# A change to a kernel

A Trainium2 kernel in raw Bass. Each change is traced through the code before it is run; then its result is given, and at the end why.

## The inputs

From the reference program:

~~~python
D_MODEL = 1024
BATCH = 1
SEQ = 512
DEPTH = 2
GRID_W = 64
CTX_LEN = 256
D_SSM = 512
D_FNET = 512
SSM_GROUP = 16
N_SSM_GROUPS = D_SSM // SSM_GROUP
STATE = 64
N_FNET_HEADS = 4
FNET_HEAD = D_FNET // N_FNET_HEADS
D_FF = 2816
N_MOD = 9
EPS = 1e-6
DT_MIN = 1e-3
DT_MAX = 1e-1
POS_BASE = 10000.0
kernel_name = "hybrid_s5_fnet_macaron_adaln_block"
_drawn_inputs = setup_inputs
def setup_inputs(seed: int = 0) -> dict:
    key = jax.random.key(seed)
    ks = jax.random.split(key, 24)
    f32 = jnp.float32
    D = D_MODEL
    G, P, H = N_SSM_GROUPS, STATE, SSM_GROUP
    nrm = lambda k, shape, s: jax.random.normal(k, shape, f32) * s
    n_idx = jnp.arange(P, dtype=f32)
    return {
        "x": nrm(ks[0], (BATCH, SEQ, D), 1.0),
        "c": nrm(ks[1], (BATCH, D), 1.0),
        "ctx": nrm(ks[2], (BATCH, CTX_LEN, D), 1.0),
        "c_ctx": nrm(ks[3], (D,), 1.0),
        "w_ada": nrm(ks[4], (DEPTH, D, N_MOD * D), 0.5 * D ** -0.5),
        "b_ada": nrm(ks[5], (DEPTH, N_MOD * D), 0.01),
        "norm_g": 1.0 + nrm(ks[6], (DEPTH, 6, D), 0.02),
        "ffn1_gu": nrm(ks[7], (DEPTH, D, 2 * D_FF), D ** -0.5),
        "ffn1_down": nrm(ks[8], (DEPTH, D_FF, D), D_FF ** -0.5),
        "ffn2_gu": nrm(ks[9], (DEPTH, D, 2 * D_FF), D ** -0.5),
        "ffn2_down": nrm(ks[10], (DEPTH, D_FF, D), D_FF ** -0.5),
        "w_in": nrm(ks[11], (DEPTH, D, D_SSM + D_FNET), D ** -0.5),
        "w_out": nrm(ks[12], (DEPTH, D_SSM + D_FNET, D), (D_SSM + D_FNET) ** -0.5),
        "ssm_lam_re": -0.5 + nrm(ks[13], (DEPTH, 2, G, P), 0.01),
        "ssm_lam_im": math.pi * n_idx + nrm(ks[14], (DEPTH, 2, G, P), 0.01),
        "ssm_log_dt": jax.random.uniform(ks[15], (DEPTH, 2, G), f32, math.log(DT_MIN), math.log(DT_MAX)),
        "ssm_b_re": nrm(ks[16], (DEPTH, 2, G, P, H), (2 * H) ** -0.5),
        "ssm_b_im": nrm(ks[17], (DEPTH, 2, G, P, H), (2 * H) ** -0.5),
        "ssm_c_re": nrm(ks[18], (DEPTH, 2, G, H, P), 2 ** -0.5),
        "ssm_c_im": nrm(ks[19], (DEPTH, 2, G, H, P), 2 ** -0.5),
        "ssm_d": nrm(ks[20], (DEPTH, D_SSM), 1.0),
        "w_glu": nrm(ks[21], (DEPTH, D_SSM, D_SSM), D_SSM ** -0.5),
        "w_fmix": nrm(ks[22], (DEPTH, N_FNET_HEADS, FNET_HEAD, FNET_HEAD), FNET_HEAD ** -0.5),
    }
def setup_inputs(seed=0):
    import zlib
    import numpy as np
    out = dict(_drawn_inputs(seed))
    spreads = {}
    factors = {'b_ada': 3.746, 'norm_g': 4.388, 'ssm_lam_re': 8.0}
    for name, (base, spread) in spreads.items():
        noise = np.random.default_rng([zlib.crc32(name.encode()), seed]).standard_normal(out[name].shape)
        drawn = base * np.exp(spread * noise) if base else spread * noise
        out[name] = __import__('jax').numpy.asarray(drawn.astype(out[name].dtype))
    for name, factor in factors.items():
        out[name] = (out[name] * factor).astype(out[name].dtype)
    return out
~~~

## The kernel

This version passes the check below. Parts that the changes do not touch are left out, as marked.

~~~python
import math
from contextlib import ExitStack
import numpy as np
import concourse.bass as bass
from concourse import mybir
DEPTH, D, SEQ, CTX = 2, 1024, 512, 256
TOK = SEQ + CTX
FF = 2816
KC = D // 128
FC = FF // 128
NMOD = 9
EPS = 1e-6
GRID_W = 64
DS = 512
HC = DS // 128
GH = 16
NST = 64
T8 = 8
NCH = TOK // T8
CCH = CTX // T8
NPAIR = 16
LD = 2 * NPAIR
QP = NPAIR // HC
QT = 2 * QP
QG = 2 * QP
STRIP = (2 * T8 - 1) * GH
NPIV = 7
RAW_SLOTS, SPLIT_SLOTS = 4, 3
# ... lines 29 to 39 left out
def build(nc, x, c, ctx_in, c_ctx, w_ada, b_ada, norm_g, ffn1_gu, ffn1_down, ffn2_gu, ffn2_down, w_in, w_out,
# ... lines 41 to 45 left out
    def sb(name, shape, kb, dt=f32):
        return nc.alloc_sbuf_tensor_at(name, shape, dt, offset=BASE + int(kb * K))
    def sem(name):
        return stack.enter_context(nc.semaphore(name))
    def scratch(name, shape):
        return nc.dram_tensor(name, shape, f32, kind="Internal").ap()
# ... lines 52 to 102 left out
    CTr = sb("CTr", [128, LD, GH], 122)
    CTi = sb("CTi", [128, LD, GH], 124)
    BbR = sb("BbR", [128, LD, GH], 126)
    BbI = sb("BbI", [128, LD, GH], 128)
    crow = sb("crow", [128, 2, 4, 128], 130)
    V = sb("V", [128, 2, QT, 128], 130)
    brow = sb("brow", [128, 2, LD, GH], 138)
    gt = sb("gt", [128, 2, QT, 128], 138)
    W = sb("W", [128, 2, QT, 128], 146)
# ... lines 112 to 114 left out
    UP = sb("UP", [128, HC, T8, NCH], 170)
    VTm = sb("VTm", [128, 2, QT, 128], 182)
    strip = sb("strip", [16, QG, STRIP], 190)
    EG = sb("EG", [128, 2, QT, NCH], 198)
    et = sb("et", [128, 2, QT, 32], 204)
    pt = sb("pt", [128, 4, LD], 204)
    piv = sb("piv", [128, NPIV, 2, LD], 206)
    seqC = sb("seqC", [128, 4, SEQ], 24)
    ctxCS = sb("ctxCS", [128, 2, 2, CTX], 32)
    seqS = sb("seqS", [128, 4, SEQ], 48)
    CW = sb("CW", [128, HC, 2, 128], 56)
# ... lines 126 to 144 stand in the diff
    sg2 = sb("sg2", [128, 2, TOK], 186)
    ostage = sb("ostage", [128, 4, D], 24)
    ps = stack.enter_context(nc.psum_tensor("ps", [128, 8, 512], f32))
    W_d = scratch("W_d", [DEPTH, HC, 128, 2 * QT * 128])
    VT_d = scratch("VT_d", [DEPTH, HC, 128, 2 * QT * 128])
    E_d = scratch("E_d", [DEPTH, HC, 128, 2 * QT * NCH])
    strip_d = scratch("strip_d", [DEPTH, HC, 16, QG * STRIP])
    u_d = scratch("u_d", [DEPTH, HC, 128, TOK])
    y_d = scratch("y_d", [DEPTH, HC, 128, QG * NCH])
    raw_ready = [sem(f"raw_ready{i}") for i in range(RAW_SLOTS)]
    w_hi = sem("w_hi")
    w_lo = sem("w_lo")
    w_used = sem("w_used")
    dve_chain, act_chain, pool_chain = sem("dve_chain"), sem("act_chain"), sem("pool_chain")
    counts = {"dve": 0, "act": 0, "pool": 0}
    def dlink(dve, ins):
        counts["dve"] += 1
        ins.then_inc(dve_chain, 1)
    def dsync(dve):
        dve.wait_ge(dve_chain, counts["dve"])
# ... lines 165 to 169 left out
    def plink(pool, ins):
        counts["pool"] += 1
        ins.then_inc(pool_chain, 1)
        pool.wait_ge(pool_chain, counts["pool"])
# ... lines 174 to 179 left out
    NPH = FC // 2
    BODIES = (NPH - 1) // 2
    ROWS = 16 * (2 + 2 * 16)
    SET_A = 16 * (2 + T8)
    SET_C = 16 * (1 + T8)
    FFN_COUNTS = {"down_ready": (KC - 1) * NPH, "gate_read": FC, "up_read": FC, "down_read": KC * (NPH + 1),
                  "mid_hi": FC, "mid_lo": FC}
# ... lines 187 to 193 stand in the diff
    gate_read = sem("gate_read")
    up_read = sem("up_read")
    down_read = sem("down_read")
    mid_hi = sem("mid_hi")
    mid_lo = sem("mid_lo")
    sq_y = sem("sq_y")
# ... lines 200 to 225 left out
    e_store = sem("e_store")
    u_store = sem("u_store")
# ... lines 228 to 230 left out
    cw = sem("cw")
    pq_ps = sem("pq_ps")
    pq = sem("pq")
    f_ps = sem("f_ps")
    f_hi = sem("f_hi")
    f_lo = sem("f_lo")
# ... lines 237 to 243 stand in the diff
    y_back = sem("y_back")
    y_sum = sem("y_sum")
    gelu = sem("gelu")
    g_hi = sem("g_hi")
    g_lo = sem("g_lo")
    glu_ps = sem("glu_ps")
# ... lines 250 to 254 left out
    set_a = [sem("set_a0"), sem("set_a1")]
    set_c = [sem("set_c0"), sem("set_c1")]
# ... lines 257 to 265 left out
        F.tag, F.layer, F.tok0, F.ride0, F.base = tag, layer, tok0, ride0, unit
# ... lines 267 to 273 left out
        N.layer, N.k, N.tok0, N.weight = layer, k, tok0, weight
# ... lines 275 to 277 left out
        N.layer, N.k, N.tok0 = layer, k, tok0
# ... lines 279 to 281 left out
        M = Section("mix", MIX_COUNTS)
        M.tag, M.layer, M.base = tag, layer, unit
        unit += 8 + 2 + 8
        M.late = [unit + 2]
        M.tok0 = CTX if layer == DEPTH - 1 else 0
        M.c0 = M.tok0 // T8
# ... lines 288 to 311 left out
    def halves(tok0):
        return [(CTX, SEQ)] if tok0 else [(0, TOK // 2), (TOK // 2, TOK // 2)]
# ... lines 314 to 317 left out
    def load_unit(sp, i, r, F_base, src):
        n = F_base + i
        if n >= RAW_SLOTS:
            sp.wait_ge(w_lo, n - RAW_SLOTS + 1 + 12 * r)
        dst = raw[:, n % RAW_SLOTS, :]
        if len(src.shape) == 3:
            dst = dst.rearrange("p (k c) -> p k c", k=src.shape[1])
        sp.dma_start(dst, src).then_inc(raw_ready[n % RAW_SLOTS], 16)
    def split_hi(act, n, r=0):
# ... lines 327 to 329 left out
        if n >= SPLIT_SLOTS:
            act.wait_ge(w_used, n - SPLIT_SLOTS + 1 + 12 * r)
        nc.scalar.activation(wH[:, n % SPLIT_SLOTS, :], raw[:, n % RAW_SLOTS, :], ACT.Copy).then_inc(w_hi, 1)
    def split_lo(dve, n, r=0):
# ... lines 334 to 336 left out
        nc.vector.tensor_tensor(wL[:, n % SPLIT_SLOTS, :], raw[:, n % RAW_SLOTS, :],
                                wH[:, n % SPLIT_SLOTS, :].bitcast(f32), ALU.subtract).then_inc(w_lo, 1)
    def three(pairs, dst, first, last):
        n = 0
        for wh, wl, xh, xl in pairs:
            for a, b in ((wh, xh), (wh, xl), (wl, xh)):
                ins = nc.tensor.matmul(dst, a, b, start=first and n == 0, stop=last and n == 3 * len(pairs) - 1)
                n += 1
        return ins
    def project(tok0, slot, wpairs, xh, xl, shift=0):
        for i, (t0, w) in enumerate(halves(tok0)):
            t0 -= shift
            ins = three([(a, b, xh[:, k, t0:t0 + w], xl[:, k, t0:t0 + w]) for k, (a, b) in enumerate(wpairs)],
                        ps[:, 2 * slot + i, 0:w], True, True)
        return ins
    def wtile(n, cols=128):
        s = n % SPLIT_SLOTS
        return (wH[:, s, :].rearrange("p (k c) -> p k c", c=cols), wL[:, s, :].rearrange("p (k c) -> p k c", c=cols))
    def first_groups(pe, base, count, pre):
        pe.wait_ge(w_lo, base + count)
        for k in range(KC):
            pe.wait_ge(h_lo, KC * pre.nth + k + 1)
            for u in range(count):
                wh, wl = wtile(base + u)
# ... lines 361 to 363 left out
                if k == KC - 1:
                    ins.then_inc(w_used, 1)
# ... lines 366 to 381 left out
    def ada_dma(pool, R, r, layer, ride_in_layer):
        if R >= 2:
            pool.wait_ge(ada_used, R - 1 + 4 * r)
        src = w_ada[layer].rearrange("(k p) n -> p k n", p=128)
        pool.dma_start(adaW[:, R % 2, :, :],
                       src[:, :, bass.ds(ride_in_layer * (RIDE * 128), RIDE * 128)]).then_inc(ada_ready[R % 2], 16)
# ... lines 388 to 406 left out
    def ada_turn(pe, R, r, bank, col):
        pe.wait_ge(ada_rows, R + 1 + 4 * r)
        nc.tensor.transpose(ps[:, bank, col:col + 128], modrow[:], ident[:]).then_inc(ada_turned, 1)
# ... lines 410 to 423 left out
    def ffn_tensor(pe, F, pre):
        def gate_up(i, r, j, later, ride, units=(0, 1)):
            for u in units:
# ... lines 427 to 436 left out
                pe.wait_ge(w_lo, n + 1 + 12 * r)
                wh, wl = wtile(n)
                project(F.tok0, 2 * j + u, [(wh[:, k, :], wl[:, k, :]) for k in range(KC)], hH, hL)\
                    .then_inc(w_used, 1)
        def down(i, r, p, last):
            n = F.base + i
            pe.wait_ge(w_lo, n + 2 + 12 * r)
# ... lines 444 to 459 left out
            ins.then_inc(w_used, 2)
# ... lines 461 to 478 left out
    def ffn_scalar(act, F, N):
        def gate(i, r, f, ride):
            act.wait_ge(w_used, F.base + i + 1 + 12 * r)
# ... lines 482 to 489 left out
        def up(i, r, f):
            act.wait_ge(up_read, F.n0["up_read"] + f + 1 + 4 * r)
            nc.scalar.activation(midH[:, f % 4, F.tok0:TOK], midF[:, f % 2, F.tok0:TOK], ACT.Copy).then_inc(mid_hi, 1)
# ... lines 493 to 509 left out
    def ffn_vector(dve, F):
        for m in range(KC):
            nc.vector.memset(yT[:, m, F.tok0:TOK], 0.0).then_inc(down_read, 1)
        def up(i, r, f):
            dve.wait_ge(w_used, F.base + i + 1 + 12 * r)
# ... lines 515 to 522 left out
            nc.vector.tensor_tensor(midL[:, f % 4, F.tok0:TOK], midF[:, f % 2, F.tok0:TOK],
                                    midH[:, f % 4, F.tok0:TOK].bitcast(f32), ALU.subtract).then_inc(mid_lo, 1)
        def down(i, r, p):
            for m in range(KC):
                if m < KC - 1:
                    dve.wait_ge(down_ready, F.n0["down_ready"] + 7 * p + m + 1 + 14 * r)
                else:
                    dve.wait_ge(w_used, F.base + i + 2 + 12 * r)
                dve.wait_ge(down_read, F.n0["down_read"] + 8 * p + m + 1 + 16 * r)
                nc.vector.tensor_tensor(sb_pair(yT[:, m, :], F.tok0), ps_pair(m % 4, F.tok0),
                                        sb_pair(yT[:, m, :], F.tok0), ALU.add).then_inc(down_read, 1)
# ... lines 534 to 585 left out
    def spread_matmuls(pe, bank_ctx, bank_lat, tok0):
        for b in range(tok0 // 128, TOK // 128):
            bank, col = (bank_ctx, b * 128) if b < 2 else (bank_lat, b * 128 - CTX)
# ... lines 589 to 603 left out
    def root(act, bank, tok0, nth, ready, done):
        b = tok0 // 128
        act.wait_ge(ready, nth + 1)
        nc.scalar.activation(sumsq[:, b:6], ps[:, bank, b:6], ACT.Sqrt, bias=ones[:, 1:2], scale=1.0 / D).then_inc(done, 1)
# ... lines 608 to 619 left out
        for t0, t1, v in token_segments(N.tok0):
# ... lines 621 to 689 left out
    def quarter_scratch(t, layer, q, n):
        return t[layer, q].rearrange("p (a t c) -> p a t c", a=2, t=QT, c=n)
    def mix_sync(sp, M, pre):
# ... lines 693 to 700 left out
        sp.wait_ge(w_used, M.base)
        for i, (bt, ct) in enumerate(((b_re, c_re), (b_im, c_im))):
            sp.dma_start(brow[:, i], bt[l].rearrange("d (q g) p h -> (g p) (d q) h", g=2)).then_inc(rows, 16)
            cv = ct[l].rearrange("d (a b g) h p -> b h (d a) g p", a=2, b=8, g=2)
            for b in range(8):
                for g in range(2):
                    sp.dma_start(crow[b * GH:(b + 1) * GH, i, :, g * NST:(g + 1) * NST], cv[b, :, :, g, :])\
# ... lines 708 to 711 left out
        sp.dma_start(fmixW[:], w_fmix[l].rearrange("n p d -> p n d")).then_inc(fmix_in, 16)
        sp.dma_start(headDft[:], dft_head).then_inc(fmix_in, 16)
        for i in range(RAW_SLOTS + 2, 12):
            load_unit(sp, i, 0, M.base, units[i])
        sp.wait_ge(w_used, M.base + 8)
        sp.dma_start(seqC[:], dft_lat[0]).then_inc(dft, 16)
# ... lines 718 to 764 stand in the diff
        tt = nc.gpsimd.tensor_tensor
        plink(pool, nc.gpsimd.tensor_copy(piv[:, 0, 0, :], P8R[:, l * LD:(l + 1) * LD]))
        plink(pool, nc.gpsimd.tensor_copy(piv[:, 0, 1, :], P8I[:, l * LD:(l + 1) * LD]))
        for i in range(NPIV - 1):
            a, b, na, nb = piv[:, i, 0, :], piv[:, i, 1, :], piv[:, i + 1, 0, :], piv[:, i + 1, 1, :]
            plink(pool, tt(pt[:, 0], a, a, ALU.mult))
            plink(pool, tt(pt[:, 1], b, b, ALU.mult))
            plink(pool, tt(pt[:, 2], pt[:, 0], pt[:, 1], ALU.subtract))
            plink(pool, tt(pt[:, 0], a, b, ALU.mult))
            plink(pool, tt(pt[:, 3], pt[:, 0], pt[:, 0], ALU.add))
            plink(pool, tt(pt[:, 0], pt[:, 2], pt[:, 2], ALU.mult))
            plink(pool, tt(pt[:, 1], pt[:, 3], pt[:, 3], ALU.mult))
            plink(pool, tt(pt[:, 0], pt[:, 0], pt[:, 1], ALU.add))
            plink(pool, nc.gpsimd.tensor_scalar(pt[:, 0], pt[:, 0], -0.5, 1.5, ALU.mult, ALU.add))
            plink(pool, tt(na, pt[:, 2], pt[:, 0], ALU.mult))
            plink(pool, tt(nb, pt[:, 3], pt[:, 0], ALU.mult))
# ... lines 781 to 805 stand in the diff
        for i in range(2):
            for a in range(4):
                ins = nc.tensor.transpose(ps[:, 4 + i, a * 128:(a + 1) * 128], crow[:, i, a, :], ident[:])
        ins.then_inc(ct_ps, 1)
        first_groups(pe, M.base, 2, pre)
        def proj(m):
            pe.wait_ge(proj_read, M.n0["proj_read"] + m - 1)
            pe.wait_ge(w_lo, M.base + m + 1)
            wh, wl = wtile(M.base + m)
            project(tok0 if m >= HC else 0, m % 2, [(wh[:, k, :], wl[:, k, :]) for k in range(KC)], hH, hL)\
                .then_inc(w_used, 1)
        def matrices(q):
# ... lines 818 to 822 left out
            for a in range(2):
                for t in range(QT):
                    bank, col = 4 + 2 * a + t // 4, (t % 4) * 128
                    ins = nc.tensor.transpose(ps[:, bank, col:col + 128], V[:, a, t, :], ident[:])
# ... lines 827 to 829 left out
            for g2 in range(2):
                rows = slice(g2 * NST, (g2 + 1) * NST)
                for p in range(QP):
                    bank, col = 4 + 2 * g2 + p // 2, (p % 2) * STRIP
                    fwd, bwd = q * QP + p, NPAIR + q * QP + p
                    parts = [(col + T8 * GH, col + STRIP, [(BbR, fwd, W[rows, 0, p, 0:112]), (BbI, fwd, W[rows, 1, p, 0:112])]),
                             (col, col + 112, [(BbR, bwd, W[rows, 0, QP + p, 16:128]), (BbI, bwd, W[rows, 1, QP + p, 16:128])]),
                             (col + 112, col + 128, [(BbR, fwd, CTr[rows, fwd, :]), (BbI, fwd, CTi[rows, fwd, :]),
# ... lines 838 to 850 left out
        for n in range(HC):
            for a in range(2):
                col = (n % 2) * 256 + a * 128
                ins = nc.tensor.matmul(ps[:, n // 2, col:col + 128], headDft[:, a, :], fmixW[:, n, :], start=True, stop=True)
# ... lines 855 to 858 left out
        def channels(n):
            if n:
                pe.wait_ge(pq, M.n0["pq"] + n)
            for b in range(b0, 6):
                i = b - b0
                ins = nc.tensor.matmul(ps[:, 2 + i // 2, (i % 2) * 256:(i % 2) * 256 + 256],
                                       XF[:, n, b * 128:(b + 1) * 128], CW[:, n].rearrange("p a d -> p (a d)"),
                                       start=True, stop=True)
            ins.then_inc(pq_ps, 1)
        def tokens(n):
            pe.wait_ge(pq, M.n0["pq"] + n + 1)
            if n == 0:
                pe.wait_ge(dft, M.n0["dft"] + 48)
            if n >= 2:
                pe.wait_ge(f_lo, M.n0["f_lo"] + n - 1)
            bl, bc = (5, 6) if n % 2 == 0 else (7, 0)
            for v, bank, w, blocks in ((LAT, bl, SEQ, range(2, 6)), (CTXV, bc, CTX, range(b0, 2))):
                todo = [(b, a) for b in blocks for a in range(2)]
                for k, (b, a) in enumerate(todo):
                    if v == LAT:
                        rhs = (seqC, seqS)[a][:, b - 2, :]
                    else:
# ... lines 881 to 910 stand in the diff
                rows = slice(g2 * NST, (g2 + 1) * NST)
# ... lines 912 to 936 stand in the diff
                pe.wait_ge(o_read, M.n0["o_read"] + m - 3)
            n = M.base + 10 + m
            pe.wait_ge(w_lo, n + 1)
            wh, wl = wtile(n)
            project(tok0, m % 4, [(wh[:, k, :], wl[:, k, :]) for k in range(KC)], hH, hL).then_inc(w_used, 1)
    def mix_scalar(act, M, N):
        l, tok0, c0 = M.layer, M.tok0, M.c0
        T = TOK - tok0
        act.wait_ge(ct_ps, M.n0["ct_ps"] + 1)
        nc.scalar.activation(CTr[:].rearrange("p t h -> p (t h)"), ps[:, 4, :], ACT.Copy)
        nc.scalar.activation(CTi[:].rearrange("p t h -> p (t h)"), ps[:, 5, :], ACT.Copy, scale=-1.0)\
            .then_inc(ct, 1)
        def proj(m):
            act.wait_ge(w_used, M.base + m + 1)
            if m < HC:
                half = NCH // 2
                for h in range(2):
                    ins = nc.scalar.activation(UP[:, m, :, h * half:(h + 1) * half].rearrange("p t c -> p c t"),
                                               ps[:, 2 * (m % 2) + h, 0:TOK // 2].rearrange("p (c t) -> p c t", t=T8),
                                               ACT.Copy)
                ins.then_inc(proj_read, 1)
                act.wait_ge(proj_read, M.n0["proj_read"] + m + 1)
                act.dma_start(u_d[l, m].rearrange("p (t c) -> p t c", t=T8), UP[:, m]).then_inc(u_store, 16)
            else:
                nc.scalar.activation(sb_pair(XF[:, m - HC, :], tok0), ps_pair(m % 2, tok0), ACT.Copy)\
                    .then_inc(proj_read, 1)
            split_hi(act, M.base + m + 3)
        for q in range(HC):
# ... lines 965 to 969 left out
            nc.scalar.activation(VTm[:].rearrange("p a t c -> p (a t c)"), ps[:, 4:8, :].rearrange("p b c -> p (b c)"),
                                 ACT.Copy).then_inc(vt, 1)
            act.wait_ge(vt, M.n0["vt"] + q + 1)
            act.dma_start(quarter_scratch(VT_d, l, q, 128), VTm[:]).then_inc(gen_store, 16)
            act.wait_ge(w_made, M.n0["w_made"] + q + 1)
            act.dma_start(quarter_scratch(W_d, l, q, 128), W[:]).then_inc(gen_store, 16)
            act.wait_ge(tz_ps, M.n0["tz_ps"] + q + 1)
            for g2 in range(2):
                for a in range(2):
                    g0 = 4 * a + g2
                    ins = nc.scalar.activation(strip[:, g0:g0 + 3:2, :],
                                               ps[0:GH, 4 + 2 * g2 + a, 0:2 * STRIP].rearrange("p (b c) -> p b c", b=2),
                                               ACT.Copy)
            ins.then_inc(strip_taken, 1)
            act.wait_ge(strip_taken, M.n0["strip_taken"] + q + 1)
            act.dma_start(strip_d[l, q].rearrange("p (g c) -> p g c", g=QG), strip[:]).then_inc(gen_store, 16)
        act.wait_ge(cw_ps, M.n0["cw_ps"] + 1)
        nc.scalar.activation(CW[:].rearrange("p n a d -> p (n a d)"), ps[:, 0:2, :].rearrange("p b c -> p (b c)"),
                             ACT.Copy).then_inc(cw, 1)
# ... lines 989 to 991 left out
        for n in range(HC):
            act.wait_ge(f_ps, M.n0["f_ps"] + n + 1)
            for t0, t1, v in token_segments(tok0):
                ins = nc.scalar.activation(hH[:, HC + n, t0:t1], fbanks(n)[v], ACT.Copy)
            ins.then_inc(f_hi, 1)
        def take_y(q):
# ... lines 998 to 1021 stand in the diff
            else:
                act.wait_ge(w_used, M.base + 9 + m // 2)
            if m >= 2:
                act.wait_ge(gated, M.n0["gated"] + m - 1)
            dst = sg2[:, m % 2, 0:T]
            if not tok0:
                dst = dst.rearrange("p (h w) -> p h w", h=2)
            nc.scalar.activation(dst, ps_pair(m, tok0), ACT.Sigmoid).then_inc(sig, 1)
        def cat(m):
            act.wait_ge(gated, M.n0["gated"] + m + 1)
            nc.scalar.activation(by_chunk(hH, m, tok0), zt[:, m % 2, 0:T].rearrange("p (t c) -> p t c", t=T8), ACT.Copy)\
# ... lines 1033 to 1044 left out
    def by_chunk(t, m, tok0):
        return t[:, m, tok0:TOK].rearrange("p (c t) -> p t c", t=T8)
    def mix_vector(dve, M, pre):
        l, tok0, c0 = M.layer, M.tok0, M.c0
        T = TOK - tok0
        tt, stt = nc.vector.tensor_tensor, nc.vector.scalar_tensor_tensor
        L0 = l * LD
        dve.wait_ge(rows, M.n0["rows"] + ROWS)
        fr, fi = (x[:, L0:L0 + LD].unsqueeze(2).broadcast_to([128, LD, GH]) for x in (cfR, cfI))
# ... lines 1054 to 1069 left out
        def state_in(q):
# ... lines 1071 to 1073 left out
            for d, (k0, k1) in enumerate(((T8 - 1, 0), (0, T8 - 1))):
                t0 = d * NPAIR + q * QP
                br, bi = four(BbR, t0), four(BbI, t0)
                pr, pi = powers(LkR, k0, k1, t0), powers(LkI, k0, k1, t0)
# ... lines 1078 to 1087 left out
        def state_out(q):
# ... lines 1089 to 1092 left out
            for d, (k0, k1) in enumerate(((1, T8), (T8, 1))):
                t0 = d * NPAIR + q * QP
                cr, ci = four(CTr, t0), four(CTi, t0)
                pr, pi = powers(LkR, k0, k1, t0), powers(LkI, k0, k1, t0)
                for x, y, o, op in ((cr, ci, 0, ALU.add), (ci, cr, 1, ALU.subtract)):
                    dsync(dve)
                    dlink(dve, tt(tiles(gt, 0, d), x, pr, ALU.mult))
                    dlink(dve, tt(tiles(gt, 1, d), y, pi, ALU.mult))
                    dsync(dve)
# ... lines 1102 to 1104 left out
                    else:
                        dlink(dve, ins)
# ... lines 1107 to 1111 left out
        dve.wait_ge(u_store, M.n0["u_store"] + 16 * HC)
        nb = 6 - tok0 // 128
        def channels(n):
            dve.wait_ge(pq_ps, M.n0["pq_ps"] + n + 1)
            if n >= 2:
                dve.wait_ge(f_ps, M.n0["f_ps"] + n - 1)
            nc.vector.tensor_copy(PQ[:, n % 2, 6 - nb:6].rearrange("p b a d -> p (b a d)"),
                                  ps[:, 2:2 + nb // 2, :].rearrange("p b c -> p (b c)")).then_inc(pq, 1)
        def fourier_rest(n):
            bl, bc = (5, 6) if n % 2 == 0 else (7, 0)
            dve.wait_ge(f_hi, M.n0["f_hi"] + n + 1)
            for t0, t1, v in token_segments(tok0):
# ... lines 1124 to 1135 stand in the diff
                dve.wait_ge(states, M.n0["states"] + q)
            if q == 0:
# ... lines 1138 to 1146 stand in the diff
                    ins = tt(o[:, ts, j0:j1], src[a], e, ALU.mult)
                    last = d == 1 and j0 == CCH and o is zd
                    if last:
                        ins.then_inc(b_read, 1)
                    else:
                        dlink(dve, ins)
            dsync(dve)
            dve.wait_ge(b_read, M.n0["b_read"] + q + 1)
            dlink(dve, tt(za[:], za[:], zb[:], ALU.add))
            dlink(dve, tt(zc[:], zc[:], zd[:], ALU.subtract))
            dsync(dve)
            for t in range(QT):
# ... lines 1159 to 1198 stand in the diff
                dve.wait_ge(cat_hi, M.n0["cat_hi"] + m - 1)
                dve.wait_ge(cat_lo, M.n0["cat_lo"] + m - 1)
            tt(zt[:, m % 2, 0:T], G[:, m, 0:T], sg2[:, m % 2, 0:T], ALU.mult).then_inc(gated, 1)
        def cat_rest(m):
            dve.wait_ge(cat_hi, M.n0["cat_hi"] + m + 1)
            tt(by_chunk(hL, m, tok0), zt[:, m % 2, 0:T].rearrange("p (t c) -> p t c", t=T8),
               by_chunk(hH, m, tok0).bitcast(f32), ALU.subtract).then_inc(cat_lo, 1)
# ... lines 1206 to 1212 left out
        for m in range(KC):
            dve.wait_ge(w_used, M.base + 11 + m)
# ... lines 1215 to 1243 left out
    def start_tensor(pe):
# ... lines 1245 to 1255 left out
        for m in range(KC):
# ... lines 1257 to 1259 left out
            for b in range(6):
                bank, col = (2 * (m % 2), b * 128) if b < 2 else (2 * (m % 2) + 1, b * 128 - CTX)
# ... lines 1262 to 1274 left out
    def start_scalar(act):
# ... lines 1276 to 1278 left out
        nc.scalar.activation(lamT[:].rearrange("p a c -> p (a c)"), ps[:, 6, 0:256], ACT.Copy).then_inc(s_lam, 1)
        nc.scalar.activation(gT[:], ps[:, 6, 256:352], ACT.Copy).then_inc(s_parT, 1)
        nc.scalar.activation(adaB[:].rearrange("p (l m) -> p l m", l=DEPTH),
                             ps[:, 7, 0:256].rearrange("p (l m) -> p l m", l=DEPTH)[:, :, 0:72], ACT.Copy).then_inc(s_parT, 1)
        nc.scalar.activation(skipD[:], ps[:, 6, 400:408], ACT.Copy).then_inc(s_parT, 1)
# ... lines 1284 to 1287 left out
        nc.scalar.activation(r8[:], lamT[:, 1, 0:64], ACT.Exp, scale=float(T8)).then_inc(s_trig, 1)
# ... lines 1289 to 1291 left out
        for m in range(KC):
            act.wait_ge(s_xps, m + 1)
            nc.scalar.activation(xT[:, m, 0:CTX], ps[:, 2 * (m % 2), 0:CTX], ACT.Copy).then_inc(s_xctx, 1)
# ... lines 1295 to 1300 left out
    def start_vector(dve):
        tt, ts_, stt = nc.vector.tensor_tensor, nc.vector.tensor_scalar, nc.vector.scalar_tensor_tensor
        dve.wait_ge(s_exp, 1)
        tt(prow[:, 5, :].rearrange("p (g s) -> p g s", g=2), prow[:, 0, :].rearrange("p (g s) -> p g s", g=2),
           pdt[:, 2:4].unsqueeze(2).broadcast_to([128, 2, NST]), ALU.mult).then_inc(s_dt, 1)
# ... lines 1306 to 1316 left out
        for m in range(KC):
# ... lines 1318 to 1325 left out
            tt(xT[:, m, CTX:TOK].rearrange("p (r c) -> p r c", c=GRID_W),
               ps[:, 2 * (m % 2) + 1, 0:SEQ].rearrange("p (r c) -> p r c", c=GRID_W), pos, ALU.add).then_inc(s_xlat, 1)
        dve.wait_ge(s_trig, 4)
        mag, sn, sh, cs = lt[:, 0, :], lt[:, 3, :], lt[:, 4, :], lt[:, 5, :]
        t0, t1, t2, t3 = (lt[:, 6 + i, :] for i in range(4))
# ... lines 1331 to 1371 left out
    def end_tensor(pe, N):
        wait_x(pe, N, POOL_CHUNKS[-1])
        wait_x(pe, N, DVE_CHUNKS[-1])
        for b in range(4):
            if b >= 2:
                pe.wait_ge(s_ocp, b - 1)
            for m in range(KC):
                bank = 4 + 2 * (b % 2) + m // 4
# ... lines 1380 to 1382 left out
    def end_scalar(act, N):
        for b in range(4):
            act.wait_ge(s_ops, b + 1)
            bank = 4 + 2 * (b % 2)
            nc.scalar.activation(ostage[:, b, :], ps[:, bank:bank + 2, :].rearrange("p b c -> p (b c)"), ACT.Copy)\
                .then_inc(s_ocp, 1)
    def end_sync(sp):
# ... lines 1390 to 1393 left out
        for M in (M0, M1):
            sp.wait_ge(u_store, M.n0["u_store"] + 16 * HC)
            sp.wait_ge(gen_store, M.n0["gen_store"] + 48 * HC)
            sp.wait_ge(e_store, M.n0["e_store"] + 16 * HC)
            sp.wait_ge(y_store, M.n0["y_store"] + 16 * HC)
# ... lines 1399 to 1470 left out
def kernel(**inputs):
# ... lines 1472 to 1476 left out
    for name in _INS + list(tables):
        a = np.ascontiguousarray(inputs[name]) if name in _INS else tables[name]
        arrays[f"in_{name}_dram"] = a
        args.append(nc.dram_tensor(f"in_{name}_dram", a.shape, mybir.dt.from_np(a.dtype), kind="ExternalInput").ap())
    args.append(nc.dram_tensor("out_0_dram", (1, SEQ, D), f32, kind="ExternalOutput").ap())
# ... lines 1482 to 1484 left out
~~~

## The check

Each version is built for the chip and then run in the instruction-level simulator with its race detector on. The run must end, and the outputs must be finite and agree with the reference within bounds. A version can fail by a data race, a semaphore race, a deadlock, NaN or inf, wrong values, a read of memory that it has not written, or a refusal by the build. The simulator fills memory that was never written with NaN and refuses most reads of bytes that still belong to an earlier tile.

## Change 1, to the kernel above

~~~diff
--- before.py
+++ after.py
@@ -126,19 +126,17 @@
     PQ = sb("PQ", [128, 2, 6, 2, 128], 170)
     UP2 = sb("UP2", [128, HC, T8, NCH], 24)
     G = sb("G", [128, HC, TOK], 48)
-    Ws, VTs, Tz, Es = [], [], [], []
-    for s in range(2):
-        o = 122 + 26 * s
-        Ws.append(sb(f"Ws{s}", [128, 2, QT, 128], o))
-        VTs.append(sb(f"VTs{s}", [128, 2, QT, 128], o + 8))
-        Tz.append(sb(f"Tz{s}", [128, QG, 128], o + 16))
-        Es.append(sb(f"Es{s}", [128, 2, QT, NCH], o + 20))
-    UC = sb("UC", [128, 2, QG, NCH], 174)
-    za, zb, zc, zd = (sb(n, [128, QT, NCH], 180 + 3 * i) for i, n in enumerate(["za", "zb", "zc", "zd"]))
-    SR = sb("SR", [128, QT, NCH], 192)
-    SI = sb("SI", [128, QT, NCH], 195)
-    YC = sb("YC", [128, QG, NCH], 198)
-    YP = sb("YP", [128, TOK], 201)
+    Ws = [sb("Ws0", [128, 2, QT, 128], 122), sb("Ws1", [128, 2, QT, 128], 162)]
+    VTs = [sb("VTs0", [128, 2, QT, 128], 130), sb("VTs1", [128, 2, QT, 128], 154)]
+    Tz = [sb("Tz0", [128, QG, 128], 138), sb("Tz1", [128, QG, 128], 176)]
+    Es = [sb("Es0", [128, 2, QT, NCH], 142), sb("Es1", [128, 2, QT, NCH], 148)]
+    UC = [sb(f"UC{q}", [128, QG, NCH], kb) for q, kb in enumerate((204, 170, 173, 57))]
+    zp = sb("zp", [128, QT, NCH], 180)
+    za, zb, zc, zd = (sb(n, [128, QT, NCH], 183 + 3 * i) for i, n in enumerate(["za", "zb", "zc", "zd"]))
+    SR = sb("SR", [128, QT, NCH], 195)
+    SI = sb("SI", [128, QT, NCH], 198)
+    YC = sb("YC", [128, QG, NCH], 201)
+    YP = sb("YP", [128, TOK], 204)
     gH = sb("gH", [128, HC, TOK], 122, f32r)
     gL = sb("gL", [128, HC, TOK], 134, f32r)
     zt = sb("zt", [128, 2, TOK], 180)
@@ -187,7 +185,7 @@
     MIX_COUNTS = {"proj_read": 8, "rows": ROWS, "fmix_in": 32, "ct_ps": 1, "ct": 1, "v_made": HC, "w_made": HC, "vt_ps": HC, "vt": HC,
                   "tz_ps": HC, "strip_taken": HC, "e_store": 16 * HC, "u_store": 16 * HC, "gen_store": 48 * HC, "dft": 48,
                   "cw_ps": 1, "cw": 1, "pq_ps": HC, "pq": HC, "f_ps": HC, "f_hi": HC, "f_lo": HC, "u_back": 16,
-                  "b_ps": HC, "b_read": HC, "states": HC, "y_ps": HC, "y_taken": HC, "y_store": 16 * HC, "y_back": 16 * QG * HC,
+                  "b_ps": HC, "b_read": HC, "scanned": HC, "states": HC, "states_im": HC - 1, "y_ps": HC, "y_taken": HC, "y_store": 16 * HC, "y_back": 16 * QG * HC,
                   "y_sum": HC, "gelu": HC, "g_hi": HC, "g_lo": HC, "glu_ps": 2, "sig": HC, "gated": HC, "cat_hi": HC,
                   "cat_lo": HC, "o_read": 8, "set_a": 2 * SET_A, "set_c": 2 * SET_C}
     down_ready = sem("down_ready")
@@ -237,7 +235,9 @@
     u_back = sem("u_back")
     b_ps = sem("b_ps")
     b_read = sem("b_read")
+    scanned = sem("scanned")
     states = sem("states")
+    states_im = sem("states_im")
     y_ps = sem("y_ps")
     y_taken = sem("y_taken")
     y_store = sem("y_store")
@@ -718,47 +718,57 @@
         sp.dma_start(seqS[:], dft_lat[1]).then_inc(dft, 16)
         sp.dma_start(ctxCS[:], dft_ctx).then_inc(dft, 16)
         sp.wait_ge(gen_store, M.n0["gen_store"] + 16 * 3 * HC)
+        sp.wait_ge(u_store, M.n0["u_store"] + 16 * HC)
         sp.wait_ge(e_store, M.n0["e_store"] + 16 * HC)
-        def load_set(q):
-            s = q % 2
-            sp.dma_start(VTs[s][:], quarter_scratch(VT_d, l, q, 128)).then_inc(set_a[s], 16)
-            sp.dma_start(Es[s][:], quarter_scratch(E_d, l, q, NCH)).then_inc(set_a[s], 16)
-            sp.dma_start(Ws[s][:], quarter_scratch(W_d, l, q, 128)).then_inc(set_c[s], 16)
+        def load_states(q):
+            sp.dma_start(VTs[q % 2][:], quarter_scratch(VT_d, l, q, 128)).then_inc(set_a[q % 2], 16)
+        def load_phases(q):
+            sp.dma_start(Es[q % 2][:], quarter_scratch(E_d, l, q, NCH)).then_inc(set_a[q % 2], 16)
+        def load_chunks(q):
+            uv = u_d[l, q].rearrange("(g h) (t c) -> t h g c", g=QG, t=T8)
+            for t in range(T8):
+                sp.dma_start(UC[q][t * GH:(t + 1) * GH, :, :], uv[t]).then_inc(set_a[q % 2], 16)
+        def load_w(q):
+            sp.dma_start(Ws[q % 2][:], quarter_scratch(W_d, l, q, 128)).then_inc(set_c[q % 2], 16)
+        def load_toeplitz(q):
             sv = strip_d[l, q].rearrange("h (g w) -> h g w", w=STRIP)
             for t in range(T8):
-                sp.dma_start(Tz[s][t * GH:(t + 1) * GH, :, :], sv[:, :, (T8 - 1 - t) * GH:(T8 - 1 - t) * GH + 128])\
-                    .then_inc(set_c[s], 16)
-        def load_chunks(q):
-            s = q % 2
-            uv = u_d[l, q].rearrange("(g h) (t c) -> t h g c", g=QG, t=T8)
-            for t in range(T8):
-                sp.dma_start(UC[t * GH:(t + 1) * GH, s, :, :], uv[t]).then_inc(set_a[s], 16)
-        load_set(0)
-        sp.wait_ge(u_store, M.n0["u_store"] + 16 * HC)
+                sp.dma_start(Tz[q % 2][t * GH:(t + 1) * GH, :, :], sv[:, :, (T8 - 1 - t) * GH:(T8 - 1 - t) * GH + 128])\
+                    .then_inc(set_c[q % 2], 16)
+        load_chunks(0)
+        load_states(0)
+        load_phases(0)
+        load_w(0)
+        load_toeplitz(0)
+        sp.wait_ge(pq, M.n0["pq"] + HC)
+        load_phases(1)
+        load_states(1)
+        load_w(1)
+        sp.wait_ge(f_ps, M.n0["f_ps"] + HC - 1)
+        load_chunks(1)
         sp.wait_ge(f_ps, M.n0["f_ps"] + HC)
-        load_chunks(0)
-        load_set(1)
-        load_chunks(1)
+        load_toeplitz(1)
+        load_chunks(2)
+        load_states(2)
         sp.dma_start(UP2[:], u_d[l].rearrange("m p (t c) -> p m t c", t=T8)).then_inc(u_back, 16)
-        for q in range(HC):
-            if q + 2 < HC:
-                sp.wait_ge(y_ps, M.n0["y_ps"] + q + 1)
-                sp.wait_ge(states, M.n0["states"] + q + 1)
-                load_set(q + 2)
-                load_chunks(q + 2)
-            sp.wait_ge(y_taken, M.n0["y_taken"] + q + 1)
-            yv = y_d[l, q].rearrange("p (g c) -> p g c", g=QG)
-            sp.dma_start(yv[:, :, M.c0:NCH], YC[:, :, M.c0:NCH]).then_inc(y_store, 16)
-            sp.wait_ge(y_store, M.n0["y_store"] + 16 * (q + 1))
-            if q >= 1:
-                sp.wait_ge(gelu, M.n0["gelu"] + q)
-            yv = y_d[l, q].rearrange("(t h) (g c) -> g h t c", t=T8, g=QG)
-            nch = NCH - M.c0
-            for g in range(QG):
-                sp.dma_start(YP[g * GH:(g + 1) * GH, 0:T8 * nch].rearrange("h (t c) -> h t c", t=T8),
-                             yv[g][:, :, M.c0:NCH]).then_inc(y_back, 16)
+        load_chunks(3)
+        for q in range(2, HC):
+            if q > 2:
+                sp.wait_ge(b_ps, M.n0["b_ps"] + q - 1)
+                load_states(q)
+            sp.wait_ge(states, M.n0["states"] + q - 1)
+            if q > 2:
+                sp.wait_ge(states_im, M.n0["states_im"] + q - 2)
+            load_phases(q)
+            sp.wait_ge(y_ps, M.n0["y_ps"] + q - 1)
+            load_w(q)
+            load_toeplitz(q)
         for i in range(12, 18):
             load_unit(sp, i, 0, M.base, units[i])
+    STATE_SEGS = ((0, 0, NCH - 1, slice(1, NCH)), (1, 0, CCH - 1, slice(CCH - 2, None, -1)),
+                  (1, CCH - 1, NCH - 1, slice(NCH - 1, CCH - 1, -1)))
+    def state_bank(q):
+        return 0 if q else 1
     def mix_pool(pool, M, pre):
         l = M.layer
         pool.wait_ge(h_lo, KC * pre.nth + KC)
@@ -781,25 +791,39 @@
         for q in range(HC):
             if q:
                 pool.wait_ge(e_store, M.n0["e_store"] + 16 * q)
-            for d in range(2):
-                plink(pool, nc.gpsimd.memset(EG[:, 0, d * QP:(d + 1) * QP, 0:1], 1.0))
-                plink(pool, nc.gpsimd.memset(EG[:, 1, d * QP:(d + 1) * QP, 0:1], 0.0))
+            plink(pool, nc.gpsimd.memset(EG[:, 0, :, 0:1], 1.0))
+            plink(pool, nc.gpsimd.memset(EG[:, 1, :, 0:1], 0.0))
             for i in range(NPIV):
                 n = 1 << i
                 w = min(n, NCH - n)
-                for d in range(2):
-                    ts = slice(d * QP, (d + 1) * QP)
-                    er, ei = EG[:, 0, ts, 0:w], EG[:, 1, ts, 0:w]
-                    pr, pi = (piv[:, i, j, d * NPAIR + q * QP:d * NPAIR + (q + 1) * QP].unsqueeze(2)
-                              .broadcast_to([128, QP, w]) for j in range(2))
-                    a, b = et[:, 0, ts, 0:w], et[:, 1, ts, 0:w]
-                    plink(pool, tt(a, er, pr, ALU.mult))
-                    plink(pool, tt(b, ei, pi, ALU.mult))
-                    plink(pool, tt(EG[:, 0, ts, n:n + w], a, b, ALU.subtract))
-                    plink(pool, tt(a, er, pi, ALU.mult))
-                    plink(pool, tt(b, ei, pr, ALU.mult))
-                    plink(pool, tt(EG[:, 1, ts, n:n + w], a, b, ALU.add))
+                def both(x):
+                    return x.rearrange("p (d t) c -> p d t c", d=2)
+                er, ei = both(EG[:, 0, :, 0:w]), both(EG[:, 1, :, 0:w])
+                pr, pi = (piv[:, i, j, :].rearrange("p (d g) -> p d g", d=2)[:, :, q * QP:(q + 1) * QP].unsqueeze(3)
+                          .broadcast_to([128, 2, QP, w]) for j in range(2))
+                a, b = both(et[:, 0, :, 0:w]), both(et[:, 1, :, 0:w])
+                plink(pool, tt(a, er, pr, ALU.mult))
+                plink(pool, tt(b, ei, pi, ALU.mult))
+                plink(pool, tt(both(EG[:, 0, :, n:n + w]), a, b, ALU.subtract))
+                plink(pool, tt(a, er, pi, ALU.mult))
+                plink(pool, tt(b, ei, pr, ALU.mult))
+                plink(pool, tt(both(EG[:, 1, :, n:n + w]), a, b, ALU.add))
             pool.dma_start(quarter_scratch(E_d, l, q, NCH), EG[:]).then_inc(e_store, 16)
+        for q in range(1, HC):
+            pool.wait_ge(scanned, M.n0["scanned"] + q + 1)
+            pool.wait_ge(y_ps, M.n0["y_ps"] + q)
+            e = Es[q % 2]
+            for d, j0, j1, cols in STATE_SEGS:
+                ts = slice(d * QP, (d + 1) * QP)
+                plink(pool, tt(SI[:, ts, cols], zd[:, ts, j0:j1], e[:, 0, ts, j0:j1], ALU.mult))
+            plink(pool, tt(zp[:], zb[:], e[:, 1], ALU.mult))
+            for d, j0, j1, cols in STATE_SEGS:
+                ts = slice(d * QP, (d + 1) * QP)
+                ins = tt(SI[:, ts, cols], SI[:, ts, cols], zp[:, ts, j0:j1], ALU.add)
+                if d == 1 and j0:
+                    ins.then_inc(states_im, 1)
+                else:
+                    plink(pool, ins)
     def mix_tensor(pe, M, pre):
         l, tok0 = M.layer, M.tok0
         pe.wait_ge(rows, M.n0["rows"] + ROWS)
@@ -881,30 +905,27 @@
                         rhs = ctxCS[:, a, b, :]
                     ins = nc.tensor.matmul(ps[:, bank, 0:w], PQ[:, n % 2, b, a, :], rhs, start=k == 0, stop=k == len(todo) - 1)
             ins.then_inc(f_ps, 1)
-        channels(0)
-        for n in range(HC):
-            if n + 1 < HC:
-                channels(n + 1)
-            tokens(n)
         def state_inputs(q):
             s = q % 2
             pe.wait_ge(set_a[s], M.n0["set_a"] + SET_A * (q // 2 + 1))
             if q:
                 pe.wait_ge(b_read, M.n0["b_read"] + q)
-            else:
+            if q == 1:
                 pe.wait_ge(f_lo, M.n0["f_lo"] + HC)
             for a in range(2):
                 for t in range(QT):
                     for g2 in range(2):
                         rows = slice(g2 * NST, (g2 + 1) * NST)
-                        bank, col = 2 * a + t // QP, (t % QP) * NCH
+                        bank, col = state_bank(q) + 2 * a + t // QP, (t % QP) * NCH
                         ins = nc.tensor.matmul(ps[rows, bank, col:col + NCH], VTs[s][:, a, t, rows],
-                                               UC[:, s, 2 * (t % QP) + g2, :], start=True, stop=True)
+                                               UC[q][:, 2 * (t % QP) + g2, :], start=True, stop=True)
             ins.then_inc(b_ps, 1)
         def outputs(q):
             s, c0 = q % 2, M.c0
             pe.wait_ge(set_c[s], M.n0["set_c"] + SET_C * (q // 2 + 1))
             pe.wait_ge(states, M.n0["states"] + q + 1)
+            if q:
+                pe.wait_ge(states_im, M.n0["states_im"] + q)
             if q >= 2:
                 pe.wait_ge(y_taken, M.n0["y_taken"] + q - 1)
             for g2 in range(2):
@@ -912,25 +933,39 @@
                 bank = 4 + 2 * (q % 2) + g2
                 for p in range(QP):
                     dst = ps[:, bank, p * NCH + c0:(p + 1) * NCH]
-                    nc.tensor.matmul(dst, Tz[s][:, 2 * p + g2, :], UC[:, s, 2 * p + g2, c0:NCH], start=True, stop=False)
+                    nc.tensor.matmul(dst, Tz[s][:, 2 * p + g2, :], UC[q][:, 2 * p + g2, c0:NCH], start=True, stop=False)
                     for d in range(2):
                         t = d * QP + p
                         nc.tensor.matmul(dst, Ws[s][rows, 0, t, :], SR[rows, t, c0:NCH], start=False, stop=False)
                         ins = nc.tensor.matmul(dst, Ws[s][rows, 1, t, :], SI[rows, t, c0:NCH], start=False, stop=d == 1)
             ins.then_inc(y_ps, 1)
+        channels(0)
+        channels(1)
+        tokens(0)
+        channels(2)
+        tokens(1)
+        pe.wait_ge(pq, M.n0["pq"] + 3)
         state_inputs(0)
+        tokens(2)
+        pe.wait_ge(b_read, M.n0["b_read"] + 1)
+        channels(3)
+        tokens(3)
         for q in range(HC):
             if q + 1 < HC:
                 state_inputs(q + 1)
             outputs(q)
-        pe.wait_ge(g_lo, M.n0["g_lo"] + HC)
-        for m in range(HC):
-            n = M.base + 8 + m // 2
-            pe.wait_ge(w_lo, n + 1)
-            wh, wl = wtile(n, 256)
-            cols = slice((m % 2) * 128, (m % 2) * 128 + 128)
-            ins = project(tok0, m, [(wh[:, k, cols], wl[:, k, cols]) for k in range(HC)], gH, gL, shift=tok0)
-            ins.then_inc(w_used if m % 2 else glu_ps, 1)
+        pe.wait_ge(w_lo, M.base + 10)
+        for k in range(HC):
+            pe.wait_ge(g_lo, M.n0["g_lo"] + k + 1)
+            for m in range(HC):
+                wh, wl = wtile(M.base + 8 + m // 2, 256)
+                cols = slice((m % 2) * 128, (m % 2) * 128 + 128)
+                for i, (t0, w) in enumerate(halves(tok0)):
+                    t0 -= tok0
+                    ins = three([(wh[:, k, cols], wl[:, k, cols], gH[:, k, t0:t0 + w], gL[:, k, t0:t0 + w])],
+                                ps[:, 2 * m + i, 0:w], k == 0, k == HC - 1)
+                if k == HC - 1:
+                    ins.then_inc(w_used if m % 2 else glu_ps, 1)
         pe.wait_ge(cat_lo, M.n0["cat_lo"] + HC)
         for m in range(KC):
             if m >= 4:
@@ -998,24 +1033,34 @@
             act.wait_ge(y_ps, M.n0["y_ps"] + q + 1)
             if q:
                 act.wait_ge(y_store, M.n0["y_store"] + 16 * q)
-            else:
-                act.wait_ge(e_store, M.n0["e_store"] + 16 * HC)
             for g2 in range(2):
                 ins = nc.scalar.activation(YC[:, g2::2, c0:NCH],
                                            ps[:, 4 + 2 * (q % 2) + g2, 0:QP * NCH]
                                            .rearrange("p (a c) -> p a c", a=QP)[:, :, c0:NCH], ACT.Copy)
             ins.then_inc(y_taken, 1)
+            act.wait_ge(y_taken, M.n0["y_taken"] + q + 1)
+            act.dma_start(y_d[l, q].rearrange("p (g c) -> p g c", g=QG)[:, :, c0:NCH], YC[:, :, c0:NCH])\
+                .then_inc(y_store, 16)
+            act.wait_ge(y_store, M.n0["y_store"] + 16 * (q + 1))
+            if q:
+                act.wait_ge(gelu, M.n0["gelu"] + q)
+            yv = y_d[l, q].rearrange("(t h) (g c) -> g h t c", t=T8, g=QG)
+            for g in range(QG):
+                act.dma_start(YP[g * GH:(g + 1) * GH, 0:T].rearrange("h (t c) -> h t c", t=T8),
+                              yv[g][:, :, c0:NCH]).then_inc(y_back, 16)
         def do_gelu(q):
             act.wait_ge(y_sum, M.n0["y_sum"] + q + 1)
             nc.scalar.activation(G[:, q, 0:T], YP[:, 0:T], ACT.Gelu_apprx_tanh).then_inc(gelu, 1)
-        take_y(0)
+        def round_g(q):
+            act.wait_ge(gelu, M.n0["gelu"] + q + 1)
+            nc.scalar.activation(gH[:, q, 0:T], G[:, q, 0:T], ACT.Copy).then_inc(g_hi, 1)
         for q in range(HC):
-            if q + 1 < HC:
-                take_y(q + 1)
+            take_y(q)
+            if q == HC - 1:
+                for i in range(HC - 1):
+                    round_g(i)
             do_gelu(q)
-        act.wait_ge(gelu, M.n0["gelu"] + HC)
-        for m in range(HC):
-            nc.scalar.activation(gH[:, m, 0:T], G[:, m, 0:T], ACT.Copy).then_inc(g_hi, 1)
+        round_g(HC - 1)
         def gate(m):
             if m % 2 == 0:
                 act.wait_ge(glu_ps, M.n0["glu_ps"] + m // 2 + 1)
@@ -1124,12 +1169,7 @@
                 src = ps[:, bl, 0:SEQ] if v == LAT else ps[:, bc, 0:CTX]
                 ins = tt(hL[:, HC + n, t0:t1], src, hH[:, HC + n, t0:t1].bitcast(f32), ALU.subtract)
             ins.then_inc(f_lo, 1)
-        channels(0)
-        for n in range(HC):
-            if n + 1 < HC:
-                channels(n + 1)
-            fourier_rest(n)
-        def rotate(q):
+        def turn(q):
             s = q % 2
             dve.wait_ge(b_ps, M.n0["b_ps"] + q + 1)
             if q:
@@ -1138,9 +1178,12 @@
                 for x in (SR, SI):
                     nc.vector.memset(x[:, 0:QP, 0:1], 0.0)
                     dlink(dve, nc.vector.memset(x[:, QP:QT, CCH - 1:CCH], 0.0))
+            if q >= 2:
+                dve.wait_ge(states_im, M.n0["states_im"] + q - 1)
             segs = [(0, 0, NCH, slice(0, NCH)), (1, 0, CCH, slice(CCH - 1, None, -1)), (1, CCH, NCH, slice(NCH - 1, CCH - 1, -1))]
             for d, j0, j1, cols in segs:
-                src = [ps[:, 2 * a + d, 0:QP * NCH].rearrange("p (t c) -> p t c", c=NCH)[:, :, cols] for a in range(2)]
+                src = [ps[:, state_bank(q) + 2 * a + d, 0:QP * NCH].rearrange("p (t c) -> p t c", c=NCH)[:, :, cols]
+                       for a in range(2)]
                 ts = slice(d * QP, (d + 1) * QP)
                 er, ei = Es[s][:, 0, ts, j0:j1], Es[s][:, 1, ts, j0:j1]
                 for o, a, e in ((za, 0, er), (zb, 1, ei), (zc, 1, er), (zd, 0, ei)):
@@ -1159,40 +1202,58 @@
                 col = L0 + (t // QP) * NPAIR + q * QP + t % QP
                 decay = r8[:, col:col + 1].broadcast_to([128, NCH])
                 dlink(dve, nc.vector.tensor_tensor_scan(zb[:, t, :], decay, za[:, t, :], 0.0, ALU.mult, ALU.add))
-                dlink(dve, nc.vector.tensor_tensor_scan(zd[:, t, :], decay, zc[:, t, :], 0.0, ALU.mult, ALU.add))
-            if q:
+                ins = nc.vector.tensor_tensor_scan(zd[:, t, :], decay, zc[:, t, :], 0.0, ALU.mult, ALU.add)
+                if t < QT - 1:
+                    dlink(dve, ins)
+                else:
+                    ins.then_inc(scanned, 1)
+        def turn_back(q, o, x, y, op, last):
+            s = q % 2
+            dve.wait_ge(scanned, M.n0["scanned"] + q + 1)
+            if q and o is SR:
                 dve.wait_ge(y_ps, M.n0["y_ps"] + q)
             dsync(dve)
-            outs = [(0, 0, NCH - 1, slice(1, NCH)), (1, 0, CCH - 1, slice(CCH - 2, None, -1)),
-                    (1, CCH - 1, NCH - 1, slice(NCH - 1, CCH - 1, -1))]
-            for o, x, y, op in ((SR, zb, zd, ALU.subtract), (SI, zd, zb, ALU.add)):
-                dsync(dve)
-                dlink(dve, tt(za[:], x[:], Es[s][:, 0], ALU.mult))
-                dlink(dve, tt(zc[:], y[:], Es[s][:, 1], ALU.mult))
-                dsync(dve)
-                for d, j0, j1, cols in outs:
-                    ts = slice(d * QP, (d + 1) * QP)
-                    ins = tt(o[:, ts, cols], za[:, ts, j0:j1], zc[:, ts, j0:j1], op)
-                    if o is SI and d == 1 and j0:
-                        ins.then_inc(states, 1)
-                    else:
-                        dlink(dve, ins)
+            dlink(dve, tt(za[:], x[:], Es[s][:, 0], ALU.mult))
+            dlink(dve, tt(zc[:], y[:], Es[s][:, 1], ALU.mult))
+            dsync(dve)
+            for d, j0, j1, cols in STATE_SEGS:
+                ts = slice(d * QP, (d + 1) * QP)
+                ins = tt(o[:, ts, cols], za[:, ts, j0:j1], zc[:, ts, j0:j1], op)
+                if last and d == 1 and j0:
+                    ins.then_inc(states, 1)
+                else:
+                    dlink(dve, ins)
         def skip(q):
-            nch = NCH - c0
             if q == 0:
                 dve.wait_ge(u_back, M.n0["u_back"] + 16)
             dve.wait_ge(y_back, M.n0["y_back"] + 16 * QG * (q + 1))
             yp = YP[:, 0:T].rearrange("p (t c) -> p t c", t=T8)
             stt(yp, UP2[:, q, :, c0:NCH], skipD[:, l * HC + q:l * HC + q + 1], yp, ALU.mult, ALU.add)\
                 .then_inc(y_sum, 1)
-        rotate(0)
-        for q in range(HC):
-            if q + 1 < HC:
-                rotate(q + 1)
-            skip(q)
-        for m in range(HC):
+        channels(0)
+        channels(1)
+        fourier_rest(0)
+        channels(2)
+        fourier_rest(1)
+        turn(0)
+        turn_back(0, SR, zb, zd, ALU.subtract, False)
+        channels(3)
+        fourier_rest(2)
+        turn_back(0, SI, zd, zb, ALU.add, True)
+        fourier_rest(3)
+        for q in range(1, HC):
+            turn(q)
+            if q >= 2:
+                skip(q - 2)
+            turn_back(q, SR, zb, zd, ALU.subtract, True)
+        skip(HC - 2)
+        def rest_g(m):
             dve.wait_ge(g_hi, M.n0["g_hi"] + m + 1)
             tt(gL[:, m, 0:T], G[:, m, 0:T], gH[:, m, 0:T].bitcast(f32), ALU.subtract).then_inc(g_lo, 1)
+        for m in range(HC - 1):
+            rest_g(m)
+        skip(HC - 1)
+        rest_g(HC - 1)
         def times_gate(m):
             dve.wait_ge(sig, M.n0["sig"] + m + 1)
             if m >= 2:
~~~

### Trace

1. The hunks in order.
 - Buffers: `Ws`, `VTs`, `Tz`, `Es` are re-placed; `UC` becomes four buffers at 204, 170, 173, 57; new `zp` at 180; `za`..`zd`, `SR`, `SI`, `YC`, `YP` move up 3 KiB.
 - Counts and semaphores: `scanned` and `states_im` are new.
 - `mix_sync`: set loads are split into five loaders and reordered; the y round trip leaves SP.
 - `mix_pool`: the E loops merge both directions; a new loop writes `SI` for q of 1..3.
 - `mix_tensor`: `state_inputs(0)` moves between Fourier steps onto banks 1..4; GLU runs k-outer.
 - `mix_scalar`: y store and reload go on the ACT queue; `round_g` is split out.
 - `mix_vector`: `rotate` becomes `turn` and `turn_back`, interleaved with `channels` and `fourier_rest`.

2. Layout in KiB. Set 0: Ws0 122-130, VTs0 130-138, Tz0 138-142, Es0 142-148. Set 1: Es1 148-154, VTs1 154-162, Ws1 162-170, Tz1 176-180. UC1 170-173, UC2 173-176, zp 180-183, za..zd 183-195, SR 195-198, SI 198-201, YC 201-204, YP 204-207.
 - UC0 at 204-207 lies over `et` and `piv`; `load_chunks(0)` follows `sp.wait_ge(e_store, ... 16 * HC)`, and those stores follow the last reads of both.
 - UC0 also equals YP. ACT refills YP only after `y_ps` 1, when `outputs(0)` has finished with `UC[0]`.
 - UC3 at 57-60 lies over CW (56-60) and G[3]. It loads after `f_ps` 4, and G[3] is written after `y_ps` 4.
 - PQ is 170-182, with slot 0 at 170-176. `load_chunks(1)` waits for `f_ps` 3, which is tokens(2), the last reader of slot 0. Tz1 over slot 1 waits for `f_ps` 4.
 - The tenants of 154-170 are declared on lines left out. The `pq` HC wait covers the last `channels` read, and `gen_store` the generation.

3. PSUM. Do banks 1..4 of `state_inputs(0)` meet a live reader? Channels(2) used banks 2..4, and PE waits for `pq` 3. CW's bank 1 was drained before channels could run. tokens(1) uses 7 and 0, outside the range. channels(3) rewrites 2..4 after `b_read` 1. `state_inputs(1)` uses 0..3 after `b_read` 1 and `f_lo` 4, which covers bank 0 of tokens(3). `outputs(0)` on 4 and 5 comes later in PE order. Every pair is closed by a wait.

4. GLU writes banks 0..7 at k = 0 after `g_lo` 1. ACT issues `round_g(0)` only after `take_y(3)` and its `y_taken` 4 wait, so banks 4..7 are read by then. DVE's turn(3) precedes `rest_g(0)` and waits for `b_read` 4, so 0..3 are free. Each (m, i) group owns a bank, so `start` on the first matmul of each disturbs no other group, in line with the Trainium skill's PSUM page. glu_ps rises at m = 0 and 2, w_used at m = 1 and 3, matching `gate`. `split_hi` reaches unit base + 10 in `proj`; the matching `split_lo` calls are on lines left out.

5. Pool's SI loop. At q = 1 it waits for `scanned` 2 and `y_ps` 1, so zb and zd are ready and SI's reader is done. SI segments cover 1..95 forward, 30..0 and 95..32 backward; columns 0 and 31 keep the memset zeros. turn(2) waits for `states_im` 1 before overwriting zb and zd; turn(3) waits for 2. The last add is not plinked, but the next trip's `scanned` 3 comes from turn(2), which waited for it. SBUF operands only, so Pool may touch them.

6. Is there a cycle? ACT's do_gelu(0) needs skip(0), after turn(2). turn(2) needs `b_ps` 3 and `states_im` 1; these need `set_a[0]` at 320 and `y_ps` 1, and neither needs gelu. SP's phases(2) needs only `states` 1. Turn(3) needs states(3) after `b_ps` 2 and phases(3) after `states` 2 and `states_im` 1. At the tail, take_y(3) needs gelu 3, from skip(2), which DVE issues before `rest_g(0)`. Then rest_g(0..2) and skip(3) follow in matching order. No cycle appears on the printed lines.

7. The set semaphores. `SET_A = 16 * (2 + T8)` is 160: states 16, phases 16, chunks 128. PE waits `set_a[s] >= n0 + 160 * (q // 2 + 1)`. Can later increments meet an earlier wait?
 - `set_a[0]`: q = 0 gives 160. The next increments, `load_chunks(2)` and `load_states(2)`, follow SP's `f_ps` 4 wait. That comes from tokens(3), issued by PE after `state_inputs(0)` passed its wait at 160. Safe.
 - `set_c`: w(2) and toeplitz(2) follow `y_ps` 1, and w(3) follows `y_ps` 2, each after the earlier set_c wait. Safe.
 - `set_a[1]`: phases(1) 16, states(1) 16, then `load_chunks(1)` 128 after `f_ps` 3. After `f_ps` 4, SP issues toeplitz(1), chunks(2), states(2), UP2 and `load_chunks(3)`, which adds another 128 to `set_a[1]`.

8. Does anything between `load_chunks(1)` and `load_chunks(3)` hold SP until PE passes the 160 wait of `state_inputs(1)`? The only wait there is `f_ps` HC, which fires at the end of tokens(3). `state_inputs(1)` comes after that in PE order, and also waits for `f_lo` 4. The first SP wait that implies it passed is `b_ps` 2, at q = 3, well after chunks(3). So up to 288 of increments are outstanding against a wait for 160. For example 32 from phases and states, 112 from seven chunk transfers of q = 1 and 16 from one of q = 3 also give 160, with 16 partitions of UC1 not landed.

9. Could queue order close this? The Trainium skill's DMA page says completion is not FIFO per issuing engine, and that two in-flight DMAs sharing a semaphore can satisfy the earlier wait with the later one's completions; it asks for one semaphore per in-flight slot. Issuing both on SP therefore closes nothing. The removed loop issued `load_chunks(q + 2)` behind `y_ps` q + 1, which PE reaches only past that wait; the new early `load_chunks(3)` lost that gate.

10. The layout, banks, Pool loop and progress hold on the printed lines. The wait on `set_a[1]` at 160 can be met by increments of `load_chunks(3)`, whatever the timing of the actual run, and an ordering check on semaphores should name it. A data race on `UC[1]`, `VTs[1]` or `Es[1]` is its consequence and ranks second. The forecast is a semaphore race; what remains for a pass is that the detector treats transfers on one queue as ordered.

Verdict before the run: it fails with a semaphore race (chance of passing: 17 in 100).

### Result

The version failed with a semaphore race.

~~~text
SemaphoreRace: SP (I-407) increments semaphore 182:set_a1 from 160 to 176 and is not ordered after PE (I-4784)'s wait for it >= 160, which can be met by SP (I-376) (incremented it to 16), SP (I-377) (incremented it to 32), SP (I-380) (incremented it to 48), SP (I-381) (incremented it to 64), SP (I-382) (incremented it to 80), SP (I-383) (incremented it to 96), SP (I-384) (incremented it to 112), SP (I-385) (incremented it to 128), SP (I-386) (incremented it to 144), SP (I-387) (incremented it to 160) and also by SP (I-377) (incremented it to 32), SP (I-380) (incremented it to 48), SP (I-381) (incremented it to 64), SP (I-382) (incremented it to 80), SP (I-383) (incremented it to 96), SP (I-384) (incremented it to 112), SP (I-385) (incremented it to 128), SP (I-386) (incremented it to 144), SP (I-387) (incremented it to 160) and this update: on hardware the wait may pass after either.
~~~

## Trying a fix

Steps 7 and 8 found it. SP I-407 is the first transfer of `load_chunks(3)`, taking `set_a1` from 160 to 176. I-376 to I-387 are the ten counted increments of set 1, and PE I-4784 is the 160 wait of `state_inputs(1)`.

~~~diff
--- before.py
+++ after.py
@@ -752,9 +752,9 @@
         load_states(2)
         sp.dma_start(UP2[:], u_d[l].rearrange("m p (t c) -> p m t c", t=T8)).then_inc(u_back, 16)
-        load_chunks(3)
         for q in range(2, HC):
             if q > 2:
                 sp.wait_ge(b_ps, M.n0["b_ps"] + q - 1)
                 load_states(q)
+                load_chunks(q)
             sp.wait_ge(states, M.n0["states"] + q - 1)
             if q > 2:
~~~

At q = 3 the chunk loads now follow SP's wait for `b_ps` 2, which PE signals after its 160 wait. The total stays 320, and `load_chunks(2)` keeps its safe place. Progress gains no new dependency, since `load_states(3)` already sat behind that wait, and UC3 is still loaded before `outputs(3)` and G[3]. The other set waits recount cleanly on the printed lines; a hidden second fault in left-out tenants or Pool ordering is the remaining risk. Chance of passing: 85 in 100.

The patched version passed the check.

The run confirms that the order of `load_chunks(3)` was the fault; it was not run on a chip. The patch cures it. It gives up the early load of `UC[3]`, which now stands behind the q = 2 waits and `b_ps` 2. Behind `sp.wait_ge(y_ps, M.n0["y_ps"] + q - 1)` at q = 2 it would also be ordered; a semaphore of its own could keep the early load. Neither was tried.

## Why change 1 failed

For a wait for at least a count, an increment that it did not count, and that can meet it in place of one it counted, must be ordered after the wait or after the increments it counted. In the original kernel, `load_chunks(q + 2)` stood behind `y_ps` q + 1, which PE reaches only past the earlier set's wait.

A chip could be harmed (not run): the Trainium skill's DMA page reports stale reads when two in-flight DMAs shared a semaphore.

The trace in hindsight. Steps 7 and 8 decided it.

Step 8 is false in "The first SP wait that implies it passed is `b_ps` 2, at q = 3". At q = 2 SP waits for `y_ps` q - 1 = 1. `outputs(0)` raises that, and PE issues it after `state_inputs(1)`. That wait too stands after the early `load_chunks(3)`, so the finding holds.

The message names a different set from the example in step 8: by issue order it leaves out the whole of `load_phases(1)`, which exposes `Es[1]`. The data race ranked second was not reported; the ordered load removes its cause in the patched version. Step 2 left the tenants of 154-170 and step 4 the `split_lo` calls to lines left out; the patched version passes with both untouched.

To carry over. When a prefetch is moved earlier on a semaphore that alternate sets share, check that a wait on the issuing queue proves either that the consumer of the previous set has already passed its own wait, or that all the increments which that wait counts have arrived; issue order on one DMA queue proves neither.
